# A change to a kernel

A Trainium2 kernel in raw Bass. Each change is traced through the code before it is run; then its result is given, and at the end why.

## The inputs

From the reference program:

~~~python
D_MODEL = 1024
BATCH = 1
SEQ = 512
DEPTH = 1
GDN_HEADS = 8
GDN_DK = 128
GDN_DV = 128
SSD_HEADS = 16
SSD_HEADDIM = 64
SSD_GROUPS = 2
SSD_STATE = 128
CONV_K = 4
CHUNK = 64
D_FF = 2816
FFN_CONV_K = 3
EPS = 1e-6
GDN_QK = GDN_HEADS * GDN_DK
GDN_V = GDN_HEADS * GDN_DV
SSD_D = SSD_HEADS * SSD_HEADDIM
SSD_BC = SSD_GROUPS * SSD_STATE
SSD_HPG = SSD_HEADS // SSD_GROUPS
MIX_WIDTH = GDN_V + SSD_D
GDN_CONV_CH = 2 * GDN_QK + GDN_V
SSD_CONV_CH = SSD_D + 2 * SSD_BC
IN_SPLITS = (GDN_QK, GDN_QK, GDN_V, GDN_V, GDN_HEADS, GDN_HEADS,
             SSD_D, SSD_D, SSD_BC, SSD_BC, SSD_HEADS)
D_IN_PROJ = sum(IN_SPLITS)
DEPTH_2 = 2
Q_BLOCK = 128
NORM_EPS = 1e-6
SB_HEADS = 8
SB_HEAD_DIM = 64
SB_WIDTH = SB_HEADS * SB_HEAD_DIM
POOL_WINDOWS = (2, 4, 8, 16)
POOL_GROUPS = len(POOL_WINDOWS)
POOL_WIDTH = D_MODEL - SB_WIDTH
POOL_GROUP_DIM = POOL_WIDTH // POOL_GROUPS
EVEN_IN_WIDTH = 3 * SB_WIDTH + POOL_WIDTH
EVEN_MIX_WIDTH = SB_WIDTH + POOL_WIDTH
GLA_HEADS = 4
def setup_inputs(seed=0):
    out = dict(first_inputs(seed))
    for name, value in second_inputs(seed + 1).items():
        if name != "x":
            out[name + "_2"] = value
    return out
def setup_inputs(seed=0):
    import zlib
    import numpy as np
    out = dict(_drawn_inputs(seed))
    spreads = {}
    factors = {'ffn_conv_b': 2.775,
     'mix_norm_even_2': 5.283,
     'sb_q_gain_2': 8.0,
     'sb_k_gain_2': 8.0,
     'mix_norm_odd_2': 4.386,
     'gla_b_a_2': 26.933,
     'gla_o_gain_2': 23.639,
     'ffn_norm_2': 4.37,
     'ffn_conv_b_2': 8.0}
    for name, (base, spread) in spreads.items():
        noise = np.random.default_rng([zlib.crc32(name.encode()), seed]).standard_normal(out[name].shape)
        drawn = base * np.exp(spread * noise) if base else spread * noise
        out[name] = __import__('jax').numpy.asarray(drawn.astype(out[name].dtype))
    for name, factor in factors.items():
        out[name] = (out[name] * factor).astype(out[name].dtype)
    return out
~~~

## The kernel

This version passes the check below. Parts that the changes do not touch are left out, as marked.

~~~python
from contextlib import ExitStack
import numpy as np
import concourse.bass as bass
from concourse import mybir
F32 = mybir.dt.float32
F32R = mybir.dt.float32r
ALU = mybir.AluOpType
ACT = mybir.ActivationFunctionType
P = 128
S = 512
D = 1024
KD = D // P
# ... lines 13 to 37 left out
def program(nc, x_in, w8, w11, par_in, cst_in, small_in, out, plan):
    cols = columns()
    ctx = ExitStack()
    with ctx:
# ... lines 42 to 65 left out
        ident, ones, upper, lower, halves = (cst[:, k * P:(k + 1) * P] for k in range(5))
# ... lines 67 to 87 left out
        for at0 in (0, 8, 16):
            first_weights[at0] = [tuple(place(f"first_{n}{at0}_{j}", KD * P, FREE + (at0 + 4 * j + 2 * m) * TILE, F32R)
                                        for m, n in enumerate(("hi", "lo"))) for j in range(2)]
        acc = [ctx.enter_context(nc.psum_tensor(f"acc{j}", [P, S], F32)) for j in range(2)]
        bank = [ctx.enter_context(nc.psum_tensor(f"bank{j}", [P, S], F32)) for j in range(2, 8)]
        ss = bank[0]
        sems = {}
        def sem(name):
            if name not in sems:
                sems[name] = ctx.enter_context(nc.semaphore(name))
            return sems[name]
        params_in, small_loaded, x_loaded = sem("params_in"), sem("small_loaded"), [sem(f"x_loaded{j}") for j in range(KD // 2)]
        raw_in = [sem(f"raw_in{j}") for j in range(RAW)]
        w_hi_ready, w_lo_ready = sem("w_hi_ready"), sem("w_lo_ready")
        unit_done = sem("unit_done")
        acc_read = sem("acc_read")
        sq_ready, sq_summed, rms_ready = sem("sq_ready"), sem("sq_summed"), sem("rms_ready")
        sq_added = sem("sq_added")
        hn_ready, hh_ready, h_ready = sem("hn_ready"), sem("hh_ready"), sem("h_ready")
        tap_ready, conv_step = sem("tap_ready"), sem("conv_step")
        silu_ready, prod_ready, fh_ready, f_ready = (sem(n) for n in ("silu_ready", "prod_ready", "fh_ready", "f_ready"))
        scaled = sem("scaled")
        x_ready = sem("x_ready")
        ln_ready = sem("ln_ready")
        out_stored = sem("out_stored")
        constants_ready = sem("constants_ready")
        NORM_COLUMNS, ALL_PARAMS = 9, 16 * 9
        assert cols.start["eps"] == 0 and cols.start["g_pre_mix"] == 1
        def log_exp(act):
            nc.scalar.preload_act_table_set("natural_log_exp_and_others")
        def load_units(sp, src, n0, u0, count):
            kt = src.shape[2] // P
            def group(n0, u0, size, i):
                for j in range(size):
                    u, unit = u0 + j, n0 + j if i is None else i * RAW + (n0 + j)
                    if u >= RAW:
                        sp.wait_ge(w_lo_ready, at(u - RAW + 1, i, RAW))
                    sp.dma_start(raw[u % RAW][:, 0:kt * P],
                                 src[bass.ds(unit, 1), :, :].rearrange("a p c -> p (a c)")
                                 ).then_inc(raw_in[u % RAW], 16)
            head = count % RAW + (RAW if u0 == 0 else 0)
            group(n0, u0, head, None)
            with sp.Fori(0, (count - head) // RAW) as i:
                group(n0 + head, u0 + head, RAW, i)
        def split_hi(act, u, i, per, kt, first=None, behind=SPLIT):
            hi = whi[u % SPLIT] if first is None else first[0]
            act.wait_ge(raw_in[u % RAW], at(16 * (u // RAW + 1), i, 16 * per // RAW))
            if u >= behind and first is None:
                act.wait_ge(unit_done, at(u - behind + 1, i, per))
            nc.scalar.activation(hi[:, 0:kt * P], raw[u % RAW][:, 0:kt * P], ACT.Copy).then_inc(w_hi_ready, 1)
        def split_lo(dve, u, i, per, kt, first=None, behind=SPLIT):
            hi, lo = (whi[u % SPLIT], wlo[u % SPLIT]) if first is None else first
            dve.wait_ge(w_hi_ready, at(u + 1, i, per))
            nc.vector.tensor_tensor(lo[:, 0:kt * P], raw[u % RAW][:, 0:kt * P],
                                    hi[:, 0:kt * P].bitcast(F32), ALU.subtract).then_inc(w_lo_ready, 1)
        def last_splits(split, eng, u, j, kt, nxt):
            if nxt is None:
                split(eng, u, None, 0, kt)
            elif j == 2:
                for m in range(2):
                    split(eng, u + m, None, 0, kt, nxt[m])
            else:
                split(eng, u + 1, None, 0, kt, None, 2 * SPLIT)
        def next_splits(split, eng, c):
            split(eng, c["u"] + 3, None, 0, KD, None, 2 * SPLIT)
            if c["fan"] == 3:
                split(eng, c["u"] + 4, None, 0, KD)
        def accum(c, j):
            spare = c["spare"]
            return spare[j] if j < len(spare) else acc[(c["t"] + j) % 2]
# ... lines 158 to 163 stand in the diff
            pe.wait_ge(w_lo_ready, u0 + n)
            for k in range(KD):
                pe.wait_ge(ready[0], ready[1] + k + 1)
                for j in range(n):
                    a, (wh, wl) = c["spare"][j], (x[:, k * P:(k + 1) * P] for x in w[j])
                    nc.tensor.matmul(a[:, :], wh, tile(hi, k), start=k == 0, stop=False)
                    nc.tensor.matmul(a[:, :], wh, tile(lo, k), start=False, stop=False)
                    last = nc.tensor.matmul(a[:, :], wl, tile(hi, k), start=False, stop=k == KD - 1)
                    if k == KD - 1:
                        last.then_inc(unit_done, 1)
                if after and k in after:
                    after[k]()
        def multiply(pe, u, t, i, per, per_t, kt, hi, lo, start=True, stop=True, ready=None, part=None, c=None):
            w, a, m = u % SPLIT, acc[t % 2], None
            if c and u - c["u"] < len(c["spare"]) + 2:
                m = u - c["u"]
                a = accum(c, m)
            if not part:
                pe.wait_ge(w_lo_ready, at(u + 1, i, per))
                if m is not None:
                    pe.wait_ge(acc_read, c["t"])
                elif start and t >= 2:
                    pe.wait_ge(acc_read, at(t - 1, i, per_t))
            for k in range(kt) if part is None else range(kt * part // 4, kt * (part + 1) // 4):
                if ready:
                    pe.wait_ge(ready[0], ready[1] + k + 1)
                wh, wl = whi[w][:, k * P:(k + 1) * P], wlo[w][:, k * P:(k + 1) * P]
                nc.tensor.matmul(a[:, :], wh, tile(hi, k), start=start and k == 0, stop=False)
                nc.tensor.matmul(a[:, :], wh, tile(lo, k), start=False, stop=False)
                last = nc.tensor.matmul(a[:, :], wl, tile(hi, k), start=False, stop=stop and k == kt - 1)
            if part in (None, 3):
                last.then_inc(unit_done, 1)
        def rms_act(act, summed, r, width):
            act.wait_ge(sq_summed, summed)
            nc.scalar.activation(ln[:, :], ss[:, :], ACT.Ln, scale=1.0 / width, bias=col("eps")).then_inc(ln_ready, 1)
            act.wait_ge(ln_ready, r + 1)
            nc.scalar.activation(rs[:, :], ln[:, :], ACT.Exp, scale=-0.5).then_inc(rms_ready, 1)
        def norm_pe(pe, c):
            pe.wait_ge(params_in, 32)
            pe.wait_ge(sq_added, c["add"] + KD - 1)
            nc.tensor.matmul(ss[:, :], ones, hn[0][:, :], start=True, stop=True).then_inc(sq_summed, 1)
        NARROW = 32
        early = [tuple(place(f"early_{n}{j}", KD * P, FREE + (24 + 4 * j + 2 * m) * TILE, F32R)
                       for m, n in enumerate(("hi", "lo"))) for j in range(2)]
        tab_w = place("tab_w", KD * NARROW, FREE + 17 * TILE)
        normed_x = place("normed_x", KD * S, FREE + 40 * TILE)
        fold = place("fold", NARROW, FREE + 16 * TILE)
        def norm_act(act, c, made):
            for k in range(KD):
                act.wait_ge(*made(k))
                square(act, c, tile(X, k), k, sq, hn[0])
            split_hi(act, 0, None, 0, KD, early[0])
            act.wait_ge(params_in, 32)
            rms_act(act, c["ssum"] + 1, c["rms"], D)
            split_hi(act, 1, None, 0, KD, early[1])
            for k in range(KD):
                act.wait_ge(hn_ready, c["hn"] + k + 1)
                nc.scalar.activation(tile(HH, k), tile(normed_x, k), ACT.Copy).then_inc(hh_ready, 1)
            split_hi(act, 2, None, 0, KD, None, 2 * SPLIT)
        def norm_dve(dve, c, gain):
            for k in range(1, KD):
                dve.wait_ge(sq_ready, c["sq"] + k + 1)
                if k > 1:
                    dve.wait_ge(sq_added, c["add"] + k - 1)
                nc.vector.tensor_tensor(hn[0][:, :], hn[0][:, :], sq[k % 2][:, :], ALU.add).then_inc(sq_added, 1)
            split_lo(dve, 0, None, 0, KD, early[0])
# ... lines 230 to 264 left out
        def squares_pe(pe, c, total):
            pe.wait_ge(sq_added, c["add"] + KD - 2)
            nc.tensor.matmul(ss[:, :], ones, total[:, :], start=True, stop=False).then_inc(sq_summed, 1)
        def last_square_pe(pe, c, buffers):
            pe.wait_ge(sq_ready, c["sq"] + KD)
            nc.tensor.matmul(ss[:, :], ones, buffers[(KD - 1) % 2][:, :], start=False, stop=True).then_inc(sq_summed, 1)
# ... lines 271 to 286 left out
        def later_pe(pe, c, k0=POOLED, k1=KD):
            for k in range(k0, k1):
                pe.wait_ge(sq_ready, c["sq"] + k + 1)
                nc.tensor.matmul(ss[:, :], ones, tile(squares, k), start=k == POOLED, stop=False).then_inc(sq_summed, 1)
# ... lines 291 to 293 left out
            nc.tensor.matmul(ss[:, :], ones, tile(squares, 0), start=False, stop=True).then_inc(sq_summed, 1)
        def scale(dve, c, j, i=None, per=0, u=None):
# ... lines 296 to 298 left out
            a = accum(c, j)
# ... lines 300 to 324 left out
        def up_act(act, c):
            u0, t0, p0 = c["u"], c["t"], c["pair"]
            def body(g, i):
                def n(base, per):
                    return at(base + per * g, i, per)
                for j in range(4):
                    u, p = u0 + 4 * g + j, p0 + 2 * g + j // 2
                    act.wait_ge(unit_done, n(u0 + j + 1, 4))
                    if g or j == 3:
                        split_hi(act, u + 2, i, 4, HALF if g == KF // 2 - 1 and j >= 2 else KD)
                    act.wait_ge(scaled, n(c["scaled"] + j + 1, 4))
                    if p >= 2:
                        act.wait_ge(f_ready, n(p0 + j // 2 - 1, 2))
                    k = n((c["ffn"] * 2 * KF + j) * 4, 16)
                    w = (lambda m: col("ffn", k + m)) if i is None else (lambda m: dcol("ffn", k + m))
                    a = accum(c, 4 * g + j)
                    nc.scalar.activation(taps[j][:, :], a[:, :], ACT.Identity, scale=w(2), bias=w(3)).then_inc(tap_ready, 1)
                    if g == 0 and j == 1 and c["fan"] == 2:
                        split_hi(act, u0 + 4, None, 0, KD)
                    if j % 2:
                        act.wait_ge(acc_read, n(t0 + j, 4))
                        nc.scalar.activation(taps[j - 1][:, :], taps[j - 1][:, :], ACT.Silu).then_inc(silu_ready, 1)
                        act.wait_ge(prod_ready, n(p0 + j // 2 + 1, 2))
                        pair = n(j // 2, 2)
                        o = tile(FH, pair) if i is None else dtile(FH, pair)
                        nc.scalar.activation(o, taps[j - 1][:, :], ACT.Copy).then_inc(fh_ready, 1)
            groups(act, KF // 2, body, 2)
        def up_dve(dve, c):
            u0, t0 = c["u"], c["t"]
            def body(g, i):
                def n(base, per):
                    return at(base + per * g, i, per)
                for j in range(4):
                    scale(dve, c, 4 * g + j, i, 4)
                    if g or j == 3 or (j == 2 and c["fan"] == 2):
                        split_lo(dve, u0 + 4 * g + j + 2, i, 4, HALF if g == KF // 2 - 1 and j >= 2 else KD)
                    a = accum(c, 4 * g + j)
                    k = n((c["ffn"] * 2 * KF + j) * 4, 16)
                    w = (lambda m: col("ffn", k + m)) if i is None else (lambda m: dcol("ffn", k + m))
                    dve.wait_ge(tap_ready, n(c["tap"] + j + 1, 4))
                    nc.vector.scalar_tensor_tensor(out=taps[j][:, 1:S], in0=a[:, 0:S - 1], scalar=w(1),
                                                   in1=taps[j][:, 1:S], op0=ALU.mult,
                                                   op1=ALU.add).then_inc(conv_step, 1)
                    dve.wait_ge(conv_step, n(c["conv"] + j + 1, 4))
                    nc.vector.scalar_tensor_tensor(out=taps[j][:, 2:S], in0=a[:, 0:S - 2], scalar=w(0),
                                                   in1=taps[j][:, 2:S], op0=ALU.mult,
                                                   op1=ALU.add).then_inc(acc_read, 1)
            groups(dve, KF // 2, body, 2)
        def up_pool(pool, c):
            t0, p0 = c["t"], c["pair"]
            def body(g, i):
                def n(base, per):
                    return at(base + per * g, i, per)
                for b in range(2):
                    pool.wait_ge(silu_ready, n(p0 + b + 1, 2))
                    pool.wait_ge(acc_read, n(t0 + 2 * b + 2, 4))
                    nc.gpsimd.tensor_tensor(taps[2 * b][:, :], taps[2 * b][:, :], taps[2 * b + 1][:, :],
                                            ALU.mult).then_inc(prod_ready, 1)
                    pool.wait_ge(fh_ready, n(p0 + b + 1, 2))
                    pair = n(b, 2)
                    o, h = (tile(FL, pair), tile(FH, pair)) if i is None else (dtile(FL, pair), dtile(FH, pair))
                    nc.gpsimd.tensor_tensor(o, taps[2 * b][:, :], h.bitcast(F32), ALU.subtract).then_inc(f_ready, 1)
            groups(pool, KF // 2, body, 2)
        def up_pe(pe, c):
            u0, t0 = c["u"], c["t"]
            def body(g, i):
                if g == 0:
                    first_units(pe, c)
# ... lines 393 to 398 stand in the diff
            if c["norm"]["ahead"]:
                fan(pe, c, HH, HL, (h_ready, c["h"] - KD), {KD - 2: lambda: squares_pe(pe, c["norm"], hn[0])})
                last_square_pe(pe, c["norm"], sq)
                return
            pe.wait_ge(w_lo_ready, c["u"] + 1)
            busy(c["spare"][0], c["first"][0][0], 18)
            fan(pe, c, HH, HL, (h_ready, c["h"] - KD), {KD - 2: lambda: later_pe(pe, c["norm"], POOLED, KD - 1)})
            later_pe(pe, c["norm"], KD - 1)
        def back_pe(pe, c, kt, units, hi, lo, ready, square=False, first=None, begun=0):
            u0, t0 = c["u"], c["t"]
            per = 4 // units
            def body(g, i):
                for j in range(4):
                    h = j % units
                    multiply(pe, u0 + 4 * g + j, t0 + per * g + j // units, i, 4, per, kt,
                             hi[h] if isinstance(hi, tuple) else hi[:, h * kt * S:(h + 1) * kt * S],
                             lo[h] if isinstance(lo, tuple) else lo[:, h * kt * S:(h + 1) * kt * S],
                             start=h == 0, stop=h == units - 1,
                             ready=(ready[0], ready[1] + h * kt) if g == 0 and j < max(units, begun) else None,
                             part=3 if g == 0 and j < begun else None)
                    if first and g == 0 and j == 0:
                        first()
                    if square and g == 2 * units - 1 and j == 2:
                        squares_pe(pe, c, hn[0])
            groups(pe, 2 * units, body)
            if square:
                last_square_pe(pe, c, sq)
        def back_act(act, c, kt, units, kt_next, y=None, ahead=None):
            log_exp(act)
            def body(g, i):
                for j in range(4):
                    act.wait_ge(unit_done, at(c["u"] + 4 * g + j + 1, i, 4))
                    k = 4 * g // units + j // units
                    if y and j % 2:
                        square(act, c, acc[(c["t"] + k) % 2][:, :], k, sq, hn[0])
                    u, last = c["u"] + 4 * g + j + 2, g == 2 * units - 1 and j >= 2
                    if last and ahead and j == 3:
                        continue
                    if last and kt_next:
                        last_splits(split_hi, act, u, j, kt_next, c["next_first"])
                    elif not last:
                        split_hi(act, u, i, 4, kt)
                    if ahead and (j + 1) % units == 0:
                        ahead_act(act, *ahead, k)
            groups(act, 2 * units, body, 2 * units - 1 if y or ahead else 1)
        def back_dve(dve, c, kt, units, kt_next, dst=None, ahead=None):
            per = 4 // units
            def body(g, i):
                for j in range(4):
                    if (j + 1) % units == 0:
                        t, k = c["t"] + per * g + j // units, at(per * g + j // units, i, per)
                        x, y = (tile if i is None else dtile)(X, k), dst and (tile if i is None else dtile)(dst, k)
                        dve.wait_ge(unit_done, at(c["u"] + 4 * g + j + 1, i, 4))
                        if dst:
                            dve.wait_ge(sq_ready, at(c["sq"] + per * g + j // units + 1, i, per))
                            nc.vector.tensor_copy(y, acc[t % 2][:, :]).then_inc(acc_read, 1)
                        else:
                            nc.vector.tensor_tensor(x, x, acc[t % 2][:, :], ALU.add).then_inc(acc_read, 1)
                    u, last = c["u"] + 4 * g + j + 2, g == 2 * units - 1 and j >= 2
                    if last and ahead and j == 3:
                        continue
                    if last and kt_next:
                        last_splits(split_lo, dve, u, j, kt_next, c["next_first"])
                    elif not last:
                        split_lo(dve, u, i, 4, kt)
                    if ahead and (j + 1) % units == 0:
                        later_low(dve, *ahead, 4 * g // units + j // units)
# ... lines 466 to 489 left out
        def gla_act(act, c):
            u0, t0 = c["u"], c["t"]
            def read(j, out, func=ACT.Copy, scale=1.0, rows=P):
# ... lines 493 to 496 left out
                nc.scalar.activation(out, accum(c, j)[0:rows, :], func, scale=scale).then_inc(acc_read, 1)
# ... lines 498 to 551 left out
            nc.scalar.activation(tile(gla_r, KD - 1), accum(c, R0 + KD - 1)[:, :], ACT.Silu).then_inc(acc_read, 1)
# ... lines 553 to 562 left out
        def gla_dve(dve, c):
            u0, t0 = c["u"], c["t"]
# ... lines 565 to 568 left out
            def kdec(h):
                dve.wait_ge(g_exp, 2 * h + 1)
                dve.wait_ge(acc_read, t0 + K0 + h + 1)
# ... lines 572 to 619 left out
            def gate(k):
                dve.wait_ge(g_sq, k + 1)
                dve.wait_ge(acc_read, t0 + R0 + k + 1)
# ... lines 623 to 658 left out
        def gla_pool(pool, c):
            pool.wait_ge(acc_read, c["t"] + 1)
# ... lines 661 to 667 left out
        def gla_pe(pe, c):
            u0, t0 = c["u"], c["t"]
            def mult(j):
                multiply(pe, u0 + j, t0 + j, None, 0, 0, KD, HH, HL, c=c)
# ... lines 672 to 680 left out
            def gate(h):
                pe.wait_ge(acc_read, t0 + 1)
# ... lines 683 to 691 left out
            def turn_v(j):
                pe.wait_ge(acc_read, t0 + V0 + j + 1)
# ... lines 694 to 723 left out
            def head_sums(h):
                for k in range(2 * h, 2 * h + 2):
                    pe.wait_ge(g_sq, k + 1)
                    nc.tensor.matmul(bank[h][:, :], ones, gla_sq[k][:, :], start=k % 2 == 0, stop=k % 2 == 1).then_inc(g_sum, 1)
            for j in range(2 * GH):
                if j == 2 * GH - 2:
                    head_sums(0)
                    head_sums(1)
                    for part in range(4):
                        multiply(pe, u0 + R0 + j, t0 + R0 + j, None, 0, 0, KD, HH, HL, c=c, part=part)
# ... lines 734 to 794 left out
        def sb_act(act, c):
            u0, t0 = c["u"], c["t"]
            def read(j, out, turned=0):
# ... lines 798 to 803 left out
                nc.scalar.activation(out, accum(c, j)[:, :], ACT.Copy).then_inc(acc_read, 1)
# ... lines 805 to 807 left out
            def read_qk(m):
# ... lines 809 to 813 left out
                act.wait_ge(acc_read, t0 + 8 + m + 1)
# ... lines 815 to 866 left out
        def sb_dve(dve, c):
            u0, t0 = c["u"], c["t"]
# ... lines 869 to 960 left out
        def sb_pool(pool, c):
            step = 0
            for g in range(4):
                src, win = tile(sb_xb, g), tile(sb_win, g % 2)
                pool.wait_ge(acc_read, c["t"] + 4 + g + 1)
# ... lines 966 to 989 left out
        def sb_pe(pe, c):
            u0, t0 = c["u"], c["t"]
            def mult(j):
                multiply(pe, u0 + j, t0 + j, None, 0, 0, KD, HH, HL, c=c)
# ... lines 994 to 1049 left out
            def turn_v(j):
                pe.wait_ge(acc_read, t0 + j + 1)
# ... lines 1052 to 1111 left out
        NC, NH = S // P, 8
# ... lines 1113 to 1137 left out
        conv_out = scratch1("conv_out", 4)
        l_tab, l_arg, l_soft = (place("l_" + n, S, FREE + k * TILE) for k, n in enumerate(("tab", "arg", "soft")))
        def chunk(t, k):
            return t[:, k * P:(k + 1) * P]
        def by_chunk(t):
            return t[:, :].rearrange("p (c n) -> p c n", c=NC)
        def half_blocks(t, l, odd):
            return t.rearrange("p (m two b) -> p m two b", two=2, b=1 << l)[:, :, odd, :]
        def each_chunk(m):
            return m.unsqueeze(1).to_broadcast([P, NC, P])
        def head_of(table, cols_, base, h):
            v = table[:, base:base + NC * cols_].rearrange("p (c n) -> p c n", c=NC)
            return v[:, :, h:h + 1].to_broadcast([P, NC, P])
        def head_col(table, k, h):
            return table[:, k + h:k + h + 1]
        a_steps, a_pe, a_dve = sem("tables_act"), sem("tables_pe"), sem("tables_dve")
        def tables_in_act(act, c):
            act.wait_ge(a_pe, 1)
            nc.scalar.activation(l_tab[:, :], bank[5][:, :], ACT.Copy).then_inc(acc_read, 1)
        def tables_act(act):
            nc.scalar.activation(t_neg[:, :], col("rows", 24, 24), ACT.Exp).then_inc(a_steps, 1)
            act.wait_ge(a_dve, 2)
            nc.scalar.activation(l_soft[:, 0:128], l_arg[:, 0:128], ACT.Abs).then_inc(a_steps, 1)
            act.wait_ge(a_steps, 2)
            nc.scalar.activation(l_soft[:, 0:128], l_soft[:, 0:128], ACT.Exp, scale=-1.0).then_inc(a_steps, 1)
            act.wait_ge(a_steps, 3)
            nc.scalar.activation(l_soft[:, 0:128], l_soft[:, 0:128], ACT.Ln, bias=1.0).then_inc(a_steps, 1)
        def beta_act(act):
            act.wait_ge(a_dve, 3)
            beta = t_beta[:, :].rearrange("p (c n) -> p c n", c=NC)
            nc.scalar.activation(beta, by_chunk(t_soft)[:, :, 0:8], ACT.Exp, scale=-1.0).then_inc(a_steps, 1)
        def sums_exp_act(act):
            act.wait_ge(a_pe, 3)
            nc.scalar.activation(t_rows[0:96, :], bank[2][0:96, 0:P], ACT.Copy).then_inc(a_steps, 1)
            act.wait_ge(a_pe, 6)
            nc.scalar.activation(t_exp[:, :], bank[1][:, 0:288], ACT.Exp).then_inc(a_steps, 1)
            sums = bank[1][:, 0:96].rearrange("p (c n) -> p c n", c=NC)[:, :, 0:8]
            for table, sign in ((t_sum, 1.0), (t_negsum, -1.0)):
                nc.scalar.activation(table[:, :].rearrange("p (c n) -> p c n", c=NC), sums, ACT.Copy,
                                     scale=sign).then_inc(a_steps, 1)
            nc.scalar.activation(t_cum[:, :], bank[1][:, 0:96], ACT.Copy).then_inc(a_steps, 1)
        def tables_dve(dve):
            dve.wait_ge(a_pe, 2)
            arg, ps = l_arg[:, 0:128].rearrange("p (c n) -> p c n", c=NC), bank[0][:, 0:128].rearrange("p (c n) -> p c n", c=NC)
            nc.vector.tensor_scalar(arg[:, :, 0:8], ps[:, :, 0:8], -1.0, None, ALU.mult).then_inc(a_dve, 1)
            nc.vector.tensor_tensor(arg[:, :, 8:32], ps[:, :, 8:32],
                                    col("rows", 0, 24).unsqueeze(1).to_broadcast([P, NC, 24]), ALU.add).then_inc(a_dve, 1)
        def softplus_dve(dve):
            dve.wait_ge(a_steps, 4)
            dve.wait_ge(a_dve, 2)
            nc.vector.scalar_tensor_tensor(out=t_soft[:, :], in0=l_arg[:, 0:128], scalar=0.0, in1=l_soft[:, 0:128],
                                           op0=ALU.max, op1=ALU.add).then_inc(a_dve, 1)
            dve.wait_ge(a_dve, 3)
            nc.vector.scalar_tensor_tensor(out=t_ld[:, :].rearrange("p (c n) -> p c n", c=NC),
                                           in0=by_chunk(t_soft)[:, :, 8:32], scalar=-1.0,
                                           in1=t_neg[:, :].unsqueeze(1).to_broadcast([P, NC, 24]),
                                           op0=ALU.mult, op1=ALU.mult).then_inc(a_dve, 1)
        def beta_exp_dve(dve):
            dve.wait_ge(a_steps, 7)
            eg = t_exp[:, 0:96].rearrange("p (c n) -> p c n", c=NC)[:, :, 0:8]
            nc.vector.scalar_tensor_tensor(out=t_nbe[:, :].rearrange("p (c n) -> p c n", c=NC), in0=eg, scalar=-1.0,
                                           in1=t_beta[:, :].rearrange("p (c n) -> p c n", c=NC),
                                           op0=ALU.mult, op1=ALU.mult).then_inc(a_dve, 1)
        def tables_pe(pe, c):
            pe.wait_ge(acc_read, c["t"] + 1)
            for k in range(NC):
# ... lines 1204 to 1209 stand in the diff
                    pe.wait_ge(params_in, ALL_PARAMS)
                    for j in range(KD):
                        g = j % 4
                        last = nc.tensor.matmul(bank[5][NARROW * g:NARROW * (g + 1), :], tab_w[:, NARROW * j:NARROW * (j + 1)],
                                                tile(normed_x, j), start=j < 4, stop=j >= 4, skip_group_check=True)
                    last.then_inc(a_pe, 1)
                for m in range(2):
                    a, (wh, wl) = bank[3 + m], (x[:, k * P:(k + 1) * P] for x in early[m])
                    if k == 0:
                        pe.wait_ge(w_lo_ready, m + 1)
                    nc.tensor.matmul(a[:, :], wh, tile(HH, k), start=k == 0, stop=False)
                    nc.tensor.matmul(a[:, :], wh, tile(HL, k), start=False, stop=False)
                    last = nc.tensor.matmul(a[:, :], wl, tile(HH, k), start=False, stop=k == KD - 1)
                    if k == KD - 1:
                        last.then_inc(unit_done, 1)
        def chunk_sums_pe(pe):
            pe.wait_ge(a_dve, 4)
            nc.tensor.matmul(bank[2][0:96, 0:P], t_ld[:, :], upper, start=True, stop=True).then_inc(a_pe, 1)
            for k, m in enumerate((upper, ones, lower)):
                nc.tensor.matmul(bank[1][:, 96 * k:96 * k + 96], m, t_ld[:, :], start=True, stop=True).then_inc(a_pe, 1)
        def at_tile(name, k, n=1):
            return place(name, n * S, FREE + k * TILE)
        c_tap, c_step, c_silu = sem("l_tap_ready"), sem("l_conv_step"), sem("l_silu_ready")
        def conv_acc(c, cv):
            return bank[2 + cv.unit] if cv.unit in (1, 2) else acc[(c["t"] + cv.unit) % 2]
        def tap_act(act, c, cv):
            nc.scalar.activation(cv.out, conv_acc(c, cv)[:, :], ACT.Identity, scale=par[:, cv.col + 3:cv.col + 4],
                                 bias=par[:, cv.col + 4:cv.col + 5]).then_inc(c_tap, 1)
        def tap_dve(dve, c, cv, b):
            a, o = conv_acc(c, cv), cv.out
            if b == 1:
                dve.wait_ge(c_tap, cv.m + 1)
            else:
                dve.wait_ge(c_step, 2 * cv.m + b - 1)
            nc.vector.scalar_tensor_tensor(out=o[:, b:S], in0=a[:, 0:S - b], scalar=par[:, cv.col + 3 - b:cv.col + 4 - b],
                                           in1=o[:, b:S], op0=ALU.mult, op1=ALU.add
                                           ).then_inc(acc_read if b == 3 else c_step, 1)
        class Conv:
            def __init__(self, out, unit, col0, m):
                self.out, self.unit, self.col, self.m = out, unit, col0, m
        AM, QK, QD, KN = (at_tile("l_" + n, 8 + 8 * k, 8) for k, n in enumerate(("am", "qk", "qd", "kn")))
        conv_q, conv_k = [at_tile(f"l_q{j}", 40 + j) for j in range(2)], [at_tile(f"l_k{j}", 42 + j) for j in range(2)]
        l_sq, l_rs = [at_tile(f"l_sq{j}", 44 + j) for j in range(2)], [at_tile(f"l_rs{j}", 46 + j) for j in range(2)]
        l_qn, l_gb, l_e, l_eu, l_eg = (at_tile("l_" + n, 3 + k) for k, n in enumerate(("qn", "gb", "e", "eu", "eg")))
        l_blk, l_tmp, l_inv = at_tile("l_blk", 0, 2), at_tile("l_tmp", 2), small
        conv_v, l_z = at_tile("l_v", 40), [at_tile(f"l_z{j}", 42 + 2 * j) for j in range(2)]
        l_xt = [at_tile(f"l_xt{j}", k) for j, k in enumerate((45, 41, 43))]
        l_x, l_m, l_yt, l_small, l_t, l_vb, l_kd = (at_tile("l_" + n, k) for n, k in (
            ("x", 46), ("m", 47), ("yt", 5), ("small", 6), ("t", 7), ("vb", 3), ("kd", 4)))
        l_ors = place("l_ors", S, tab0 + 512 * 4)
        l_r, l_state = l_small[:, 0:P], l_small[:, 3 * P:4 * P]
        l_vn = [l_small[:, P:2 * P], l_small[:, 2 * P:3 * P]]
        PLANE = P * P + P
        a_dram = nc.dram_tensor("a_dram", [NH, NC * PLANE], F32, kind="Internal")
        x_dram, xt_dram = (nc.dram_tensor(n, [NH, NC * PLANE], F32, kind="Internal") for n in ("x_dram", "xt_dram"))
        def dram_head(t, h):
            return bass.AP(t, h * NC * PLANE, [[P, P], [PLANE, NC], [1, P]])
        def dram_blocks(t, h):
            return bass.AP(t, h * NC * PLANE, [[PLANE // 4, 16], [P, 32], [1, 32]])
        BATCHES = ((0, 1, 2), (3, 4, 5), (6, 7))
        BATCH_AT = (0, 64, 0)
        def batch_rows(batch):
            return slice(BATCH_AT[batch], BATCH_AT[batch] + 16 * len(BATCHES[batch]))
        def heads_until(batch):
            return BATCHES[batch][-1] + 1
        def q_conv(h):
# ... lines 1276 to 1300 left out
        def prep_act(act, c):
            u0, t0 = c["u"], c["t"]
# ... lines 1303 to 1315 left out
            for h in range(1, NH + 1):
# ... lines 1317 to 1325 left out
                for k, (conv, n) in enumerate(((conv_q, 1), (conv_k, 2))):
                    act.wait_ge(acc_read, t0 + 2 * p + n + 1)
# ... lines 1328 to 1397 left out
                nc.vector.tensor_tensor(x[:, j + 1:32, 0:j + 1], x[:, j + 1:32, 0:j + 1], t, ALU.subtract).then_inc(c_inv, 1)
            if j1 == 31 and batch:
                dve.wait_ge(c_inv, base + 62)
                nc.vector.tensor_copy(a, x.rearrange("p i j -> p j i")).then_inc(c_inv, 1)
        INVERSE_A = {(4, 1): (0, 0, 4), (5, 0): (0, 4, 8), (5, 1): (0, 8, 11), (6, 0): (0, 11, 14), (6, 1): (0, 14, 17),
                     (7, 0): (0, 17, 20), (7, 1): (0, 20, 25), (8, 0): (0, 25, 31), (8, 1): (1, 0, 2)}
        def prep_dve(dve, c):
            u0 = c["u"]
            tables_dve(dve)
            split_lo(dve, u0 + 4, None, 0, KD)
            for b in (1, 2, 3):
                tap_dve(dve, c, q_conv(0), b)
            softplus_dve(dve)
            for h in range(1, NH + 1):
                p = h - 1
                for b in (1, 2, 3):
                    tap_dve(dve, c, k_conv(p), b)
                if h > 1:
                    split_lo(dve, u0 + 2 + 2 * h, None, 0, KD)
                if p == 0:
                    beta_exp_dve(dve)
                else:
                    decayed_dve(dve, p - 1)
                if (h, 0) in INVERSE_A:
                    inverse_dve(dve, *INVERSE_A[h, 0])
                for b in (1, 2, 3):
                    tap_dve(dve, c, q_conv(h) if h < NH else v_conv(0), b)
                split_lo(dve, u0 + 3 + 2 * h, None, 0, KD)
                dve.wait_ge(s_rs, 2 * p + 1)
                nc.vector.tensor_tensor(tile(KN, p), conv_k[p % 2][:, :], l_rs[1][:, :], ALU.mult).then_inc(c_n, 1)
                dve.wait_ge(s_rs, 2 * p + 2)
                if p:
                    dve.wait_ge(p_prod, 2 * (p - 1) + SCORES)
                    dve.wait_ge(g_qd, p)
                nc.vector.scalar_tensor_tensor(out=l_qn[:, :], in0=conv_q[p % 2][:, :], scalar=P ** -0.5, in1=l_rs[0][:, :],
                                               op0=ALU.mult, op1=ALU.mult).then_inc(c_n, 1)
                if (h, 1) in INVERSE_A:
                    inverse_dve(dve, *INVERSE_A[h, 1])
        def prep_pool(pool, c):
            nc.gpsimd.memset(l_inv[:, :], 0.0).then_inc(g_zero, 1)
            pool.wait_ge(g_zero, 1)
            pool.wait_ge(z_filled, 32 * NH)
            nc.gpsimd.memset(l_inv[:, 0:1024:33], 1.0).then_inc(g_zero, 1)
        def four(out, lhs, rhs):
            for k in range(NC):
                last = nc.tensor.matmul(chunk(out, k), chunk(lhs, k), rhs if rhs is upper else chunk(rhs, k), start=True, stop=True)
            return last
        def products(pe, p):
            pe.wait_ge(c_n, 2 * p + 1)
            if p:
                pe.wait_ge(c_qk, p)
            four(bank[3], tile(KN, p), tile(KN, p)).then_inc(p_prod, 1)
            pe.wait_ge(c_n, 2 * p + 2)
            four(bank[4], tile(KN, p), l_qn).then_inc(p_prod, 1)
        def prep_pe(pe, c):
            def unit(n, part=None):
                multiply(pe, c["u"] + n, n % 2 if n in (3, 4) else c["t"] + n, None, 0, 0, KD, HH, HL, part=part)
            begin_pe(pe, c)
            tables_pe(pe, c)
            for h in range(1, NH + 1):
                p = h - 1
                unit(1 + 2 * h)
                if p == 0:
                    chunk_sums_pe(pe)
                    unit(2 + 2 * h)
                    pe.wait_ge(a_steps, 10)
                for k in range(2):
# ... lines 1465 to 1470 stand in the diff
        def yt_act(act, h, l):
            n = 2 * h + l - 4
            act.wait_ge(p_yt, n)
            if n > 1:
                act.wait_ge(p_xyt, n - 1)
            else:
                act.wait_ge(c_a, NH)
                act.wait_ge(g_eu, NH)
            nc.scalar.activation(l_yt[:, :], bank[4][:, :], ACT.Copy).then_inc(s_yt, 1)
        def z_act(act, c, h):
            act.wait_ge(unit_done, c["u"] + 18 + 2 * h + 1)
            if h >= 2:
                act.wait_ge(g_o, h - 1)
            elif h == 0:
                act.wait_ge(c_n, 2 * NH - 2)
            else:
                act.wait_ge(p_sum, 2 * NH)
            nc.scalar.activation(l_z[h % 2][:, :], acc[(c["t"] + 18 + 2 * h) % 2][:, :], ACT.Silu).then_inc(acc_read, 1)
        def v_act(act, c, h):
            act.wait_ge(acc_read, c["t"] + 17 + 2 * h + 1)
            nc.scalar.activation(conv_v[:, :], conv_v[:, :], ACT.Silu).then_inc(s_v, 1)
        def s_act(act, c, j):
            act.wait_ge(acc_read, c["t"] + 33 + j + 1)
            nc.scalar.activation(tile(conv_out, j), tile(conv_out, j), ACT.Silu).then_inc(c_silu, 1)
        def o_rms_act(act, h):
            act.wait_ge(p_osum, h + 1)
            nc.scalar.activation(l_ors[:, :], bank[3][:, :], ACT.Ln, scale=1.0 / P, bias=col("eps")).then_inc(s_oln, 1)
            act.wait_ge(s_oln, h + 1)
            nc.scalar.activation(l_ors[:, :], l_ors[:, :], ACT.Exp, scale=-0.5).then_inc(s_ors, 1)
        def heads_act(act, c):
            u0 = c["u"]
            def vn(h, k):
                act.wait_ge(p_vn, 4 * h + k + 1)
                if h == 0 and k == 0:
                    act.wait_ge(c_qk, NH)
                nc.scalar.activation(l_vn[k % 2], bank[0][:, P:2 * P], ACT.Copy).then_inc(s_vn, 1)
            v_act(act, c, 0)
            z_act(act, c, 0)
            split_hi(act, u0 + 20, None, 0, KD)
            yt_act(act, 0, 5)
            yt_act(act, 0, 6)
            for h in range(NH):
                act.wait_ge(unit_done, u0 + 19 + 2 * h + 1)
                if h < NH - 1:
                    act.wait_ge(p_vt, h + 1)
                    tap_act(act, c, v_conv(h + 1))
                else:
                    act.wait_ge(x_spread, 32 * NH)
                    tap_act(act, c, s_conv(0))
                split_hi(act, u0 + 21 + 2 * h, None, 0, KD)
                vn(h, 0)
                if h:
                    o_rms_act(act, h - 1)
                if h < NH - 1:
                    yt_act(act, h + 1, 5)
                vn(h, 1)
                if h < NH - 1:
                    v_act(act, c, h + 1)
                vn(h, 2)
                if h < NH - 1:
                    z_act(act, c, h + 1)
                else:
                    act.wait_ge(unit_done, u0 + 35)
                    tap_act(act, c, s_conv(1))
                split_hi(act, u0 + 22 + 2 * h, None, 0, KD)
                if h < NH - 1:
# ... lines 1537 to 1657 left out
        def heads_pool(pool, c):
# ... lines 1659 to 1666 left out
            def out(h):
                pool.wait_ge(c_t, h + 1)
                pool.wait_ge(acc_read, c["t"] + 18 + 2 * h + 1)
# ... lines 1670 to 1685 left out
        def heads_pe(pe, c):
# ... lines 1687 to 1765 left out
            for h in range(NH):
# ... lines 1767 to 1799 left out
                nc.tensor.matmul(bank[3][:, :], ones, l_t[:, :], start=True, stop=True).then_inc(p_osum, 1)
# ... lines 1801 to 1942 left out
        def rest_dve(dve, c, k):
# ... lines 1944 to 1947 left out
            if REST[k][1]:
                w = cols.start["ssd_conv"] + 5 * REST[k][1]
                dve.wait_ge(c_tap, m + 1)
                for b in (1, 2, 3):
                    if b > 1:
                        dve.wait_ge(c_step, 2 * m + b - 1)
                    nc.vector.scalar_tensor_tensor(out=o[:, b:S], in0=a[:, 0:S - b], scalar=par[:, w + 3 - b:w + 4 - b],
                                                   in1=o[:, b:S], op0=ALU.mult, op1=ALU.add
                                                   ).then_inc(acc_read if b == 3 else c_step, 1)
            else:
                dve.wait_ge(unit_done, u + 1)
                nc.vector.tensor_copy(o[:, :], a[:, :]).then_inc(acc_read, 1)
            if k in TAPS_FIRST:
                split_lo(dve, u + 2, None, 0, KD)
        def rest_silu(act, c, k, done=None):
            act.wait_ge(acc_read, c["t"] + 37 + k + 1)
            o = REST[k][0]
            nc.scalar.activation(o[:, :], o[:, :], ACT.Silu).then_inc(done or c_silu, 1)
        def rest_pe(pe, c, k, part=None):
            u, t, _ = unit_counts(c, k)
# ... lines 1968 to 2152 left out
        def ssd_sums(pe, g):
            for k in range(4):
                pe.wait_ge(d_sq, 4 * g + k + 1)
                nc.tensor.matmul(bank[3][:, :], ones, sd_sq[k][:, :], start=k == 0, stop=k == 3).then_inc(d_sum, 1)
# ... lines 2157 to 2247 left out
        def mix_dve(dve, c):
            for m, (k, h) in enumerate(MIX):
                u = c["u"] + m
                if h:
                    dve.wait_ge(unit_done, u + 1)
                    dve.wait_ge(sq_ready, c["sq"] + k + 1)
                    nc.vector.tensor_copy(tile(Y1, k), mix_acc(c, k)[:, :]).then_inc(acc_read, 1)
# ... lines 2255 to 2260 left out
        def mix_pe(pe, c):
            for m, (k, h) in enumerate(MIX):
                u, w, a = c["u"] + m, (c["u"] + m) % SPLIT, mix_acc(c, k)
                pe.wait_ge(w_lo_ready, u + 1)
                if h == 0 and k not in (2, 3):
                    pe.wait_ge(acc_read, c["t"] + k - 1)
# ... lines 2267 to 2314 left out
        for at_, (kind, arg) in enumerate(plan):
            c = dict(n)
            if kind in SPARE:
                at0 = 8 * FIRST[plan[at_ - 2]]
                c["fan"] = 3 if plan[at_ - 1][0] == "post" else 2
# ... lines 2320 to 2364 left out
            elif kind == "project":
# ... lines 2366 to 2369 left out
                made = lambda k, t0=c["t"]: (acc_read, t0 + k + 1)
            elif kind == "down":
# ... lines 2372 to 2374 left out
                made = lambda k, t0=c["t"]: (acc_read, t0 + k + 1)
        block = ctx.enter_context(nc.Block())
        @block.sync
        def _(sp):
# ... lines 2379 to 2384 left out
            for kind, arg, c, _ in stages:
# ... lines 2386 to 2406 left out
        def _(act):
# ... lines 2408 to 2430 left out
        def _(dve):
# ... lines 2432 to 2455 left out
        def _(pool):
# ... lines 2457 to 2474 left out
        def _(pe):
# ... lines 2476 to 2501 left out
def constants():
    r = np.arange(P)
    p, f = r[:, None], r[None, :]
    parts = [p == f, np.ones((P, P)), p <= f, p > f, p // 64 == f // 64]
    for b in (1, 2, 4, 8, 16, 32, 64):
        parts.append((p // (2 * b) == f // (2 * b)) & (p // b % 2 == 1) & (f // b % 2 == 0))
    parts += [np.where(p >= f, -1.0, 0.0), -np.ones((P, P)), np.where(p >= f, -1e30, 0.0)]
# ... lines 2509 to 2575 left out
~~~

## The check

Each version is built for the chip and then run in the instruction-level simulator with its race detector on. The run must end, and the outputs must be finite and agree with the reference within bounds. A version can fail by a data race, a semaphore race, a deadlock, NaN or inf, wrong values, a read of memory that it has not written, or a refusal by the build. The simulator fills memory that was never written with NaN and refuses most reads of bytes that still belong to an earlier tile.

## Change 1, to the kernel above

~~~diff
--- before.py
+++ after.py
@@ -158,6 +158,9 @@
         def busy(out, w, n):
             for _ in range(n):
                 nc.tensor.matmul(out[:, :], w[:, 0:P], w[:, 0:S], start=True, stop=True)
+        def keep_warm(out, n):
+            for _ in range(n):
+                nc.tensor.matmul(out[:, 0:P], ones, ones, start=True, stop=True)
         def fan(pe, c, hi, lo, ready, after=None):
             u0, n = c["u"], c["fan"]
             w = [c["first"][j] if j < 2 else (whi[(u0 + j) % SPLIT], wlo[(u0 + j) % SPLIT]) for j in range(n)]
@@ -393,6 +396,9 @@
                 for j in range(4):
                     m = 4 * g + j
                     if m >= c["fan"]:
+                        if c["fan"] == 3 and m == 5:
+                            pe.wait_ge(acc_read, t0)
+                            keep_warm(accum(c, m), 13)
                         multiply(pe, u0 + m, t0 + m, i, 4, 4, KD, HH, HL, c=None if i is not None else c)
             groups(pe, KF // 2, body, 2)
         def first_units(pe, c):
@@ -1204,6 +1210,7 @@
                 last = nc.tensor.matmul(bank[0][:, 32 * k:32 * k + 32], chunk(l_tab, k), fold[:, :], start=True, stop=True)
             last.then_inc(a_pe, 1)
         def begin_pe(pe, c):
+            keep_warm(bank[1], 8)
             for k in range(KD):
                 pe.wait_ge(h_ready, c["h"] - KD + k + 1)
                 if k == KD - 1:
@@ -1465,6 +1472,8 @@
                     pe.wait_ge(s_sq, 2 * p + k + 1)
                     nc.tensor.matmul(bank[k][:, :], ones, l_sq[k][:, :], start=True, stop=True).then_inc(p_sum, 1)
                 if p:
+                    if h == NH:
+                        keep_warm(bank[2], 8)
                     unit(2 + 2 * h)
                 if h < NH:
                     products(pe, p)
~~~

### Trace

1. Hunks.
 - Hunk 1 adds `keep_warm(out, n)`: n matmuls of `ones` by `ones` into columns 0:128 of a bank, start and stop set, no increment.
 - Hunk 2, in `up_pe`: for `fan == 3`, `m == 5`, a wait `acc_read >= t0`, then 13 such matmuls into `accum(c, 5)`.
 - Hunk 3, top of `begin_pe`: 8 into `bank[1]`, no wait.
 - Hunk 4, in `prep_pe`, `h == NH`: 8 into `bank[2]`, after the `p_sum` matmuls and before `unit(18)`.

2. Operand legality. `ones` is `cst[:, 128:256]`, SBUF, 128x128. It is already stationary in `norm_pe`, and its sibling slice `upper` is a moving operand in `chunk_sums_pe`. Both operands share one dtype. The output is 128 columns of an F32 bank, within one 2 KiB bank. The body calls `nc.tensor` directly, with `ones` in scope. Nothing is illegal here.

3. Who writes `ones` before hunk 3? `begin_pe` uses `early` weights with `w_lo_ready` at m + 1, so it follows the first norm. That norm's `norm_pe` runs `pe.wait_ge(params_in, 32)` and then multiplies by `ones` on the same queue. The stage driver is left out, but `h_ready` waits need the norm first and PE is in program order. The constants have landed.

4. Does `bank[1]` hold anything at hunk 3? Before it PE has written `ss`, which is `bank[0]`. After it, `tables_pe` uses bank 5 and bank 0, `begin_pe` uses banks 5, 3 and 4, and `chunk_sums_pe` writes `bank[1]` columns 0:288 with three start=True matmuls. `sums_exp_act` reads those columns only after `a_pe >= 6`, the last of the three. The Trainium skill says matmuls start and complete in program order, so the warm writes land first. No reader from another engine can meet them, and the start flags discard the 128s.

5. `bank[2]` at h = 8. Its one write in prep is `bank[2][0:96, 0:P]` in `chunk_sums_pe`, h = 1. Its printed reader is `t_rows` in `sums_exp_act`. Is that read finished? Steps on `a_steps`: `tables_act` gives 4, `beta_act` 5, `t_rows` 6, `t_exp` 7, the two sums 9, `t_cum` 10. PE runs `pe.wait_ge(a_steps, 10)` at h = 1, so the read has completed long before h = 8.

6. Could anything else live in `bank[2]` through h = 2..8? The diff's context completes `prep_pe`: `unit` writes through `acc` (multiply without `c`), the sums go to banks 0 and 1, and `products` to 3 and 4. `conv_acc` gives banks 3 and 4 for units 1 and 2, otherwise `acc`. No PE producer of `bank[2]` remains, and the next writers are in the later heads stage on the same queue. The p_sum matmul just before the insertion, k = 1, goes to `bank[1]`. The area is idle.

7. Hunk 2, first trips. `groups(pe, KF // 2, body, 2)` takes g = 0 with `first_units` covering m = 0, 1, 2, then multiplies m = 3, then g = 1 with m = 4 and m = 5. The insertion is met at g = 1, j = 1 only, and a middle trip such as g = 2 has m >= 8.

8. Which bank, and is the wait enough? `accum(c, 5)` is the bank that `multiply` takes when 5 < len(spare) + 2, and there its own guard is `pe.wait_ge(acc_read, c["t"])`, equal to the new wait. So with four or more spares the warm writes meet an accumulator that has no earlier use in this stage. With exactly three, it would be the `acc` used by m = 3, and `multiply` would ask for t0 + 4; the new wait would then race with DVE's reads. The `SPARE` table is left out, so the count is unseen; `fan` needs at least three.

9. `multiply` also waits `w_lo_ready >= u0 + 6`, which the warm writes precede. Did that guard older readers of a spare bank? By then `fan` has waited for every `h_ready` step of the preceding norm and m = 4 for `w_lo_ready` u0 + 5, and the `acc_read` wait covers the previous stage's counted reads. Nothing printed depends on the later wait.

10. After the warm writes, `multiply` opens with start=True at k == 0 over all 512 columns, so leftovers are overwritten; `unit_done` still comes from its last matmul. No count moves, and `acc_read >= t0` was already needed by `first_units`' neighbours m = 3 and 4 under that branch, so no cycle arises.

11. Weighing. The riskiest access is the write to `accum(c, 5)`, closed by `pe.wait_ge(acc_read, t0)` if there are at least four spares; the only doubt is that hidden length, which would give a race. Banks 1 and 2 close on printed lines. The forecast is a pass.

Verdict before the run: it passes the check (chance of passing: 83 in 100).

### Result

The version passed the check. It also gave the right result on a Trainium2 chip.

## Why change 1 passed

A near version failed with a data race:

~~~text
PsumBankConflict: PSUM bank conflict (core 0): Activation READ(bank2) and the earlier PE WRITE(bank2) both use PSUM bank 2, partitions 0-31, and nothing orders them: the earlier instruction is PE instruction #9 and engine Activation is only synchronized with PE instructions through #1.
Prior Instruction I-7565 :  PE Matmult out=[dt.float32@bank2_set:[[512, 128], [1, 128]]] in=[dt.float32@cst_62_set+128:[[1920, 128], [1, 128]], dt.float32@cst_62_set+128:[[1920, 128], [1, 128]]] start_tensor_calc=True stop_tensor_calc=True tile_size=(128, 128) tile_position=(0, 0) 
[cut]
~~~

From that version to this one:

~~~diff
--- before.py
+++ after.py
@@ -1211,5 +1211,5 @@
             last.then_inc(a_pe, 1)
         def begin_pe(pe, c):
-            keep_warm(bank[0], 8)
+            keep_warm(bank[1], 8)
             for k in range(KD):
                 pe.wait_ge(h_ready, c["h"] - KD + k + 1)
~~~

The easiest place to break is the top of `begin_pe`, where `keep_warm` runs before any wait. Just before it on PE's queue, `norm_pe` writes `ss`, which is `bank[0]` (PSUM name bank2), and `rms_act` then reads `ss` on ScalarE after `sq_summed`. The first `h_ready` wait comes only after the warm matmuls.

The near version wrote `bank[0]` there. Its message fits exactly: the prior write multiplies the slice at offset 128 (`ones`) by itself, 128 columns wide. With the norm's matmul counted as PE #1, PE #9 is the last of the eight warm ones, and Activation is ordered only through #1. The message does not print the reader; it is likely the `ACT.Ln` read of `ss`.

`keep_warm(bank[1], 8)` avoids that read. The printed ScalarE reads of `bank[1]` in `sums_exp_act` wait for `a_pe >= 6`, the last of the `chunk_sums_pe` matmuls, later on the same queue. The Trainium skill's PSUM page says matmuls complete in program order, and that different engines must be kept apart by bank and quadrant; the message applies the same rule.

The other sites hold too: `pe.wait_ge(a_steps, 10)` covers the printed `bank[2]` read, and `acc_read >= t0` covers `accum(c, 5)` given four or more spares.

The trace in hindsight. The forecast was right. Step 4 decided the place the near version broke: it set `bank[0]`, the norm's bank, apart from `bank[1]` and closed the latter with `a_pe >= 6`. It did not name the `rms_act` read, and step 11 ranked `accum(c, 5)` as riskier.

Step 4 is false in "`tables_pe` uses bank 5 and bank 0": as a PE write, `tables_pe` uses only `bank[0]`; `bank[5]` is written in `begin_pe`.

Steps 6 to 9 lean on left-out lines: the later stages, `groups` and the spare lists. Step 8's doubt about exactly three spares is likely settled for the simulated plan, since its race detector raised nothing, provided the `fan == 3` branch ran. The near run's PE #1 and #9 also bear out step 3's order.

To carry over. When dummy matmuls are added before a stage's first wait, list who may still be reading the chosen PSUM bank from the preceding stage, and pick a bank that has no such reader and whose next reader waits on a later matmul of the same queue.
